# A change to a kernel

A Trainium2 kernel in raw Bass. Each change is traced through the code before it is run; then its result is given, and at the end why.

## The inputs

From the reference program:

~~~python
D_MODEL = 1024
BATCH = 1
SEQ = 256
DEPTH = 1
HEAD_DIM = 64
NSA_HEADS = 8
NSA_GROUPS = 2
NSA_HPG = NSA_HEADS // NSA_GROUPS
CMP_LEN = 32
CMP_STRIDE = 16
CMP_HIDDEN = 256
SEL_BLOCK = 64
SEL_TOPN = 16
WINDOW = 512
SB_HEADS = 8
Q_BLOCK = 128
ROPE_THETA = 10000.0
PEER_HEADS = 8
PEER_NKEYS = 128
PEER_N_EXPERTS = PEER_NKEYS * PEER_NKEYS
PEER_QDIM = 256
PEER_TOPK = 16
PEER_CHUNK = 128
EPS = 1e-6
NEG = -1e30
NSA_W = NSA_HEADS * HEAD_DIM
KV_W = NSA_GROUPS * HEAD_DIM
SB_W = SB_HEADS * HEAD_DIM
IN_WIDTH = NSA_W + 6 * KV_W + 3 * NSA_HEADS + 3 * SB_W + 2 * D_MODEL
kernel_name = "hybrid_nsa_stickbreaking_peer_block"
_drawn_inputs = setup_inputs
def setup_inputs(seed: int = 0) -> dict:
    key = jax.random.key(seed)
    ks = jax.random.split(key, 20)
    f = jnp.float32
    nrm = lambda k, shape, sc: jax.random.normal(k, shape, f) * sc
    L = DEPTH
    return {
        "x": nrm(ks[0], (BATCH, SEQ, D_MODEL), 1.0),
        "norm1_g": 1.0 + nrm(ks[1], (L, D_MODEL), 0.02),
        "w_in": nrm(ks[2], (L, D_MODEL, IN_WIDTH), D_MODEL ** -0.5),
        "q_norm_g": 1.0 + nrm(ks[3], (L, HEAD_DIM), 0.02),
        "k_norm_g": 1.0 + nrm(ks[4], (L, 3, HEAD_DIM), 0.02),
        "cmp_pos_k": nrm(ks[5], (L, CMP_LEN, HEAD_DIM), 0.1),
        "cmp_pos_v": nrm(ks[6], (L, CMP_LEN, HEAD_DIM), 0.1),
        "cmp_k_w1": nrm(ks[7], (L, CMP_LEN * HEAD_DIM, CMP_HIDDEN), (CMP_LEN * HEAD_DIM) ** -0.5),
        "cmp_k_w2": nrm(ks[8], (L, CMP_HIDDEN, HEAD_DIM), CMP_HIDDEN ** -0.5),
        "cmp_v_w1": nrm(ks[9], (L, CMP_LEN * HEAD_DIM, CMP_HIDDEN), (CMP_LEN * HEAD_DIM) ** -0.5),
        "cmp_v_w2": nrm(ks[10], (L, CMP_HIDDEN, HEAD_DIM), CMP_HIDDEN ** -0.5),
        "w_branch_nsa": nrm(ks[11], (L, NSA_W, D_MODEL), NSA_W ** -0.5),
        "w_branch_sb": nrm(ks[12], (L, SB_W, D_MODEL), SB_W ** -0.5),
        "w_out": nrm(ks[13], (L, D_MODEL, D_MODEL), D_MODEL ** -0.5),
        "norm2_g": 1.0 + nrm(ks[14], (L, D_MODEL), 0.02),
        "peer_w_query": nrm(ks[15], (L, D_MODEL, PEER_HEADS * PEER_QDIM), D_MODEL ** -0.5),
        "peer_subkeys": nrm(ks[16], (L, 2, PEER_NKEYS, PEER_QDIM // 2), (PEER_QDIM // 2) ** -0.5),
        "peer_u": nrm(ks[17], (L, PEER_N_EXPERTS, D_MODEL), D_MODEL ** -0.5),
        "peer_v": nrm(ks[18], (L, PEER_N_EXPERTS, D_MODEL), 0.5),
    }
def setup_inputs(seed=0):
    import zlib
    import numpy as np
    out = dict(_drawn_inputs(seed))
    spreads = {}
    factors = {'q_norm_g': 4.612, 'k_norm_g': 5.526, 'cmp_pos_k': 2.995}
    for name, (base, spread) in spreads.items():
        noise = np.random.default_rng([zlib.crc32(name.encode()), seed]).standard_normal(out[name].shape)
        drawn = base * np.exp(spread * noise) if base else spread * noise
        out[name] = __import__('jax').numpy.asarray(drawn.astype(out[name].dtype))
    for name, factor in factors.items():
        out[name] = (out[name] * factor).astype(out[name].dtype)
    return out
~~~

## The kernel

This version passes the check below. Parts that the changes do not touch are left out, as marked.

~~~python
from contextlib import ExitStack
import numpy as np
import concourse.bass as bass
from concourse import mybir
F32 = mybir.dt.float32
F32R = mybir.dt.float32r
U32 = mybir.dt.uint32
ALU = mybir.AluOpType
ACT = mybir.ActivationFunctionType
AXX = mybir.AxisListType.X
P = 128
D = 1024
T = 256
TB = T // P
KT = D // P
HD = 64
NH = 8
NG = 2
NC_ = (T - 32) // 16 + 1
CL = 32
CH = 256
TOPK = 16
NK = 128
NBLK = 128
EPS = 1e-6
NEG = -1e30
SCALE = 0.125
T_KC, T_VC = 0, 1
T_KV, T_Q = (2, 3, 4, 5), (10, 11, 12, 13)
T_W1 = (6, 7, 8, 9, 14, 15, 16, 17)
T_QSB, T_KSB = 18, 22
T_VSB = 26
T_GATE = 30
T_BR = 46
T_WQ = 62
N_PRE = 78
N_ALL = N_PRE + 2 * NBLK
RING = 4
SPLIT = 3
UNROLL = 12
WARM = 3
ROUTER = 62
NGRP = T // 4
HALF = NBLK // 2
EARLY = 7
TILES_KEYS, TILES_PAIRS = 14, 25
TILES_NUMBERS = ROUTER - 2 - TILES_KEYS - TILES_PAIRS
PARAMS = dict(g2=8, qg=64, kgc=64, kgs=128, posk=16, posv=16, w2k=128, w2v=128, subk=256, gw=192)
CONSTS = dict(cos=128, sin=128, cosc=64, sinc=64, tri=128, ones=128, mask=384 + 2 * NC_, msb=384, hasc=1, fold=32)
KEPT = dict(ident=128, iota=128, iota16=16, g1=8)
def offsets(table):
    out, at = {}, 0
    for k, n in table.items():
        out[k] = (at, n)
        at += n
    return out, at
PAR, NPAR = offsets(PARAMS)
CST, NCST = offsets(CONSTS)
KEP, NKEP = offsets(KEPT)
def build(nc, x_d, wpre_d, u_d, v_d, par_d, cst_d, kep_d, out_d):
    with ExitStack() as ctx:
        def sb(name, shape, dt=F32):
            return ctx.enter_context(nc.sbuf_tensor(name, shape, dt))
        def sem(name):
            return ctx.enter_context(nc.semaphore(name))
        bank = [ctx.enter_context(nc.psum_tensor(f"bank{i}", [P, 512], F32)) for i in range(8)]
        u_bank = (bank[5], bank[3], bank[4])
        q_bank = [(bank[a], bank[b]) for a, b in ((1, 2), (4, 5), (1, 2), (4, 5), (1, 2), (0, 3), (4, 5), (1, 2))]
        big = sb("big", [P, NBLK * T])
# ... lines 70 to 74 left out
        auxh = sb("auxh", [P, SPLIT * T], F32R)
        auxl = sb("auxl", [P, SPLIT * T], F32R)
        kep = sb("kep", [P, NKEP])
        eT = sb("eT", [P, 3, T])
        gw2 = sb("gw2", [P, T, 2], F32R)
        same = sb("same", [P, 2, 4, HALF])
        oneA = sb("oneA", [P, 2, 4, 2, HALF], F32R)
        gsum = sb("gsum", [P, HALF, 4])
        oneB = sb("oneB", [P, 2, 4, P], F32R)
        flatA, flatB = (oneA[:, :, :, :, :].rearrange("p q t r k -> p (q t r k)"),
                        oneB[:, :, :, :].rearrange("p q t k -> p (q t k)"))
        flatG = gw2[:, :, :].rearrange("p t r -> p (t r)")
        ohi = [flat[:, z * T:(z + 1) * T] for flat, n in ((flatB, 4), (auxh, 3), (flatG, 1)) for z in range(n)]
        olo = [flat[:, z * T:(z + 1) * T] for flat, n in ((flatA, 4), (auxl, 3)) for z in range(n)] + [flatG[:, T:2 * T]]
        out_parts = ((0, 4, flatB, flatA), (4, 3, auxh[:, :], auxl[:, :]), (7, 1, flatG[:, 0:T], flatG[:, T:2 * T]))
        mixh, mixl = xhi[:, 0:2, :], xlo[:, 0:2, :]
# ... lines 91 to 96 left out
        at = [0]
        def carve(n, start=None):
            if start is not None:
                at[0] = start
            a = at[0]
            at[0] += n
            assert at[0] <= NBLK * T
            return big[:, a:a + n]
# ... lines 105 to 107 left out
        def pv(k):
            a, n = PAR[k]
            return par[:, a:a + n]
        def cv_(k):
            a, n = CST[k]
            return cst[:, a:a + n]
        ident = kep[:, KEP["ident"][0]:KEP["ident"][0] + P]
        iota = kep[:, KEP["iota"][0]:KEP["iota"][0] + P]
        iota16 = kep[:, KEP["iota16"][0]:KEP["iota16"][0] + 16]
        g1 = kep[:, KEP["g1"][0]:KEP["g1"][0] + 8]
        xs = carve(TB * D).rearrange("p (b d) -> p b d", b=TB)
        st = carve(64)
        eps = carve(1)
        gcq, gsq = (carve(128).rearrange("p (b d) -> p b d", b=2) for _ in range(2))
        gck, gsk = (carve(256).rearrange("p (b s d) -> p b s d", b=2, s=2) for _ in range(2))
        gcc, gsc = carve(64), carve(64)
        nrm_at = at[0]
# ... lines 125 to 164 left out
        caf, cbf = carve(256), carve(256)
        i1f, i2f = carve(256), carve(256)
        gwt = carve(256)
        stg2 = [carve(256) for _ in range(2)]
        stg = [carve(256) for _ in range(4)]
        eqt = [[carve(256) for _ in range(2)] for _ in range(2)]
        key_at = tki.bitcast(U32)
        pair_row, pair_col = caf.bitcast(U32), cbf.bitcast(U32)
        smx = carve(32)
        rs2 = carve(2)
        assert at[0] <= NBLK * T
        loaded = [sem(f"tile_loaded{i}") for i in range(RING)]
        par_in = sem("par_in")
        cst_in = sem("cst_in")
        x0_in = [sem(f"x0_in{f}") for f in range(2)]
        x1_in = [sem(f"x1_in{f}") for f in range(2)]
        w1_in = [sem(f"w1_in{z}") for z in range(8)]
        kep_in = sem("kep_in")
        hi_done = sem("hi_done")
        lo_done = sem("lo_done")
        tile_used = sem("tile_used")
        dve_step = sem("dve_step")
        act_step = sem("act_step")
        N = {}
        def S(name):
            if name not in N:
                N[name] = sem(name)
            return N[name]
        def is_split(n):
            return n not in T_W1
        def splits(n):
            return n - sum(w < n for w in T_W1)
        def slot(n):
            return splits(n) % SPLIT
# ... lines 199 to 203 left out
        def branch_tile(i):
            return T_BR + max(2 * i - 1, 0)
        def out_tile(i):
            return T_BR + min(2 * i + 2, 15)
# ... lines 208 to 210 left out
        def each_tile(eng, count, body):
            steps = count // UNROLL
            if steps > 1:
                with eng.Fori(0, steps) as i:
                    for j in range(UNROLL):
                        body(i, j)
                for j in range(count - steps * UNROLL):
                    body(steps, j)
            else:
                for j in range(count):
                    body(0, j)
        block = ctx.enter_context(nc.Block())
        @block.sync
        def _(sp):
            for f in range(2):
                c = slice(f * 512, (f + 1) * 512)
                sp.dma_start(h[:, 0, c], x_d[0:P, c]).then_inc(x0_in[f], 16)
            for f in range(2):
                c = slice(f * 512, (f + 1) * 512)
                sp.dma_start(h[:, 1, c], x_d[P:2 * P, c]).then_inc(x1_in[f], 16)
            def load(slot, src):
                sp.dma_start(raw[:, slot, :], src).then_inc(loaded[slot], 16)
            load(0, wpre_d[0])
            load(1, wpre_d[1])
            sp.dma_start(par, par_d).then_inc(par_in, 16)
            load(2, wpre_d[2])
            sp.dma_start(cst, cst_d).then_inc(cst_in, 16)
            load(3, wpre_d[3])
            w1_between = {5: (0, 1), 10: (2,), 11: (3,), 12: (4, 5), 13: (6, 7)}
            for n in range(RING, T_QSB + RING):
                if is_split(n):
                    sp.wait_ge(lo_done, splits(n) - RING + 1)
                    load(splits(n) % RING, wpre_d[n])
                for z in w1_between.get(n, ()):
                    sp.dma_start(w1[:, z, :], wpre_d[T_W1[z]]).then_inc(w1_in[z], 16)
            def stream(src, first, at_, count):
                def one(i, j):
                    sp.wait_ge(lo_done, i * UNROLL + splits(first + at_ + j - RING + 1))
                    load(splits(first + at_ + j) % RING,
                         src[bass.ds(i * UNROLL + (at_ + j), 1)].rearrange("a p c -> (a p) c"))
                each_tile(sp, count, one)
            begin = T_QSB + RING
            stream(wpre_d, 0, begin, T_WQ + 8 - begin)
            sp.wait_ge(S("h_sum"), 2 * TB)
            for b in range(TB):
                sp.dma_start(out_d[b * P:(b + 1) * P, :], h[:, b, :]).then_inc(S("h_saved"), 16)
            stream(wpre_d, 0, T_WQ + 8, N_PRE - T_WQ - 8)
            stream(u_d, N_PRE, 0, NBLK)
            stream(v_d, N_PRE + NBLK, 0, HALF)
            sp.wait_ge(S("h_saved"), 16 * TB)
            sp.wait_ge(tile_used, N_PRE + NBLK + T // 32)
            for b in range(TB):
                sp.dma_start(h[:, b, :], out_d[b * P:(b + 1) * P, :]).then_inc(S("h_back"), 16)
            stream(v_d, N_PRE + NBLK, HALF, HALF)
            for z, (b, c, w) in enumerate(out_parts_v):
                sp.wait_ge(S("out_ready"), z + 1)
                sp.dma_start(out_d[b * P:(b + 1) * P, c:c + w], h[:, b, c:c + w]).then_inc(S("stored"), 16)
            sp.wait_ge(S("stored"), 16 * len(out_parts_v))
        @block.tensor
        def _(pe):
            def need(n):
                pe.wait_ge(hi_done, splits(n + 1))
                pe.wait_ge(lo_done, splits(n + 1))
            def tposed(n, out):
                need(n)
                s = slot(n)
                for k in range(KT):
# ... lines 278 to 281 left out
                    m = pe.matmul(out, wl, xh, start=False, stop=(k == KT - 1))
                m.then_inc(tile_used, 1)
            def two_tiles_x_high_first(n, out, low_out, m, out_m, low_out_m, x_ready, both_m=None):
                need(n)
                xx = [(xhi[:, k, :], xlo[:, k, :]) if n < T_WQ else (xqh[k], xql[k]) for k in range(KT)]
# ... lines 287 to 420 left out
            def qksb_tile(j):
                tposed(T_QSB + j, bank[(0, 3)[j // 2 % 2]][:, j % 2 * T:(j % 2 + 1) * T])
# ... lines 423 to 526 left out
            def log_sums(p):
                pe.wait_ge(S("l_masked"), p + 1)
                for i in range(2):
                    L = stick_l[:, i, :]
# ... lines 531 to 659 left out
            def u_tile(i, j, base):
                n, pair = N_PRE + base + j, (base + j) // 2
                if (base + j) % 2 == 0:
                    pe.wait_ge(S("bank45_read"), i * (UNROLL // 2) + (pair + NH - 2))
                loop_need(i, n)
                s = slot(n)
                out = u_bank[pair % 3][:, ((base + j) % 2) * T:((base + j) % 2 + 1) * T]
                for k in range(KT):
                    wh, wl = hi[:, s, k * P:(k + 1) * P], lo[:, s, k * P:(k + 1) * P]
                    pe.matmul(out, wh, xhi[:, k, :], start=(k == 0), stop=False)
                    pe.matmul(out, wh, xlo[:, k, :], start=False, stop=False)
                    m = pe.matmul(out, wl, xhi[:, k, :], start=False, stop=(k == KT - 1))
                m.then_inc(tile_used, 1)
            def g_group(i, j, base):
                g = base + j
                pe.wait_ge(S("oneA_ready"), i * UNROLL + (g + 1))
                pe.wait_ge(S("oneB_ready"), i * UNROLL + (g + 1))
                pe.wait_ge(S("bank67_read"), i * UNROLL + (g + 1))
                for t in range(4):
                    m = pe.matmul(bank[6 + g % 2][:, 2 * t * HALF:2 * (t + 1) * HALF], oneB[:, g % 2, t, :],
                                  oneA[:, g % 2, t, :, :], start=True, stop=True)
                m.then_inc(S("g_ready"), 1)
            pe.wait_ge(S("bank45_read"), NH - 1)
            pe.wait_ge(S("xn_lo"), KT)
            u_tile(0, 0, 0)
# ... lines 685 to 687 left out
            for w, src in enumerate((i1f, i2f)):
                for b in range(TB):
                    m = pe.transpose(bank[6][:, w * T + b * P:w * T + (b + 1) * P], src[:, b * P:(b + 1) * P], ident)
            m.then_inc(S("keysT"), 1)
            pe.wait_ge(S("router"), 1)
            for b in range(TB):
                m = pe.transpose(bank[7][:, b * P:(b + 1) * P], gwt[:, b * P:(b + 1) * P], ident)
            m.then_inc(S("routerT"), 1)
            for j in range(ROUTER, HALF):
                u_tile(0, j, 0)
            def g_and_u(i, j):
                g_group(i, j, 0)
                u_tile(i, j, HALF)
            each_tile(pe, NGRP, g_and_u)
            g_group(0, 0, NGRP)
            def v_tile(i, j, base, first=False, parts=None):
                n = V0 + base + j
                s, z = slot(n), n % SPLIT
                loop_need(i, n)
                if parts is None:
                    pe.wait_ge(S("wlo_done"), i * UNROLL + (base + j + 1))
                for b in range(TB):
                    if parts is not None:
                        pe.wait_ge(S("wlo_done" if b else "wlo_tokens"), base + j + 1 if b else parts)
                    c0 = z * T + b * P
                    wh, wl = auxh[:, c0:c0 + P], auxl[:, c0:c0 + P]
                    three = ((wh, hi), (wh, lo), (wl, hi))
                    for st_, (a_, w_) in enumerate(three):
                        for f in range(2):
                            m = pe.matmul(bank[2 * b + f][:, :], a_, w_[:, s, f * 512:(f + 1) * 512],
                                          start=(first and st_ == 0), stop=False, skip_group_check=True)
                m.then_inc(tile_used, 1)
            def last_two():
                for b, c, w in out_parts_v:
                    for j in (NBLK - 2, NBLK - 1):
                        n = V0 + j
                        s, z = slot(n), n % SPLIT
                        if (b, c) == (0, 0):
                            loop_need(0, n)
                            pe.wait_ge(S("wlo_done"), j + 1)
                        c0 = z * T + b * P
                        wh, wl = auxh[:, c0:c0 + P], auxl[:, c0:c0 + P]
                        for st_, (a_, w_) in enumerate(((wh, hi), (wh, lo), (wl, hi))):
                            m = pe.matmul(bank[2 * b + c // 512][:, c % 512:c % 512 + w], a_, w_[:, s, c:c + w],
                                          start=False, stop=(j == NBLK - 1 and st_ == 2), skip_group_check=True)
                    m.then_inc(S("sum_ready"), 1)
            def g_and_v(i, j):
                g_group(i, j, NGRP + 1)
                v_tile(i, j, 1)
            v_tile(0, 0, 0, first=True, parts=1)
            each_tile(pe, NGRP - 1, g_and_v)
            v_tile(0, 0, HALF, parts=2)
            each_tile(pe, HALF - 3, lambda i, j: v_tile(i, j, HALF + 1))
            last_two()
        @block.scalar
        def _(act):
            own = [0]
            def link(ins):
                own[0] += 1
                ins.then_inc(act_step, 1)
                act.wait_ge(act_step, own[0])
            def split_hi(n):
                act.wait_ge(loaded[splits(n) % RING], 16 * (splits(n) // RING + 1))
                if n >= SPLIT:
                    act.wait_ge(tile_used, slot_user(n) + 1)
                act.activation(hi[:, slot(n), :], raw[:, splits(n) % RING, :], ACT.Copy).then_inc(hi_done, 1)
            def squares(b):
                act.activation(xs[:, b, :], h[:, b, :], ACT.Square, accum_out=st[:, b:b + 1]).then_inc(S("sq"), 1)
# ... lines 756 to 759 left out
            def x_hi(k, which):
                act.wait_ge(S("xT_ready"), (which * KT + k) // 2 + 1)
                act.activation(xhi[:, k, :] if which == 0 else xqh[k], bank[4 + k // 2][:, (k % 2) * T:(k % 2 + 1) * T],
                               ACT.Copy, scale=(g1 if which == 0 else pv("g2"))[:, k:k + 1]).then_inc(S("xhi_ready"), 1)
            def xn_hi(k):
                act.wait_ge(S("xn"), k + 1)
                act.activation(xhi[:, k, :], xn[:, k % 2, :], ACT.Copy).then_inc(S("xn_hi"), 1)
            LN_EXP, GELU = "natural_log_exp_and_others", "gelu_apprx_tanh_and_others"
# ... lines 768 to 978 left out
            def loop_hi(i, n):
                act.wait_ge(loaded[splits(n) % RING], i * (16 * (UNROLL // RING)) + 16 * (splits(n) // RING + 1))
                act.wait_ge(tile_used, i * UNROLL + (n - SPLIT + 1))
                act.activation(hi[:, slot(n), :], raw[:, splits(n) % RING, :], ACT.Copy).then_inc(hi_done, 1)
            def gelu_pair(i, j, base):
                if (base + j) % 2:
                    act.wait_ge(tile_used, i * UNROLL + (N_PRE + base + j + 1))
                    act.activation(big[:, bass.ds(i * (UNROLL * T) + (base + j - 1) * T, 2 * T)],
                                   u_bank[(base + j) // 2 % 3][:, :], ACT.Gelu_apprx_tanh).then_inc(S("bank45_read"), 1)
            def squares_b(i, j, base):
                g = base + j
                if g >= 2:
                    act.wait_ge(S("g_ready"), i * UNROLL + (g - 1))
                for t in range(4):
                    i2 = eT[:, 1, bass.ds(i * (4 * UNROLL) + (4 * (g % NGRP) + t), 1)]
                    m = act.activation(oneB[:, g % 2, t, :], iota, ACT.Square, bias=i2, scale=-1.0)
                m.then_inc(S("dist_sq"), 1)
            def relu_b(i, j, base):
                g = base + j
                act.wait_ge(S("dist_sq"), i * UNROLL + (g + 1))
                act.activation(oneB[:, g % 2, :, :], oneB[:, g % 2, :, :].bitcast(F32), ACT.Relu, bias=1.0,
                               scale=-1.0).then_inc(S("oneB_ready"), 1)
            def w_hi(i, b):
                s = (V0 + b) % SPLIT
                act.activation(auxh[:, s * T:(s + 1) * T], big[:, bass.ds(i * (UNROLL * T) + b * T, T)],
                               ACT.Copy).then_inc(S("whi_done"), 1)
            def w_hi_tokens(b, tb, done):
                c0 = (V0 + b) % SPLIT * T + tb * P
                act.activation(auxh[:, c0:c0 + P], big[:, b * T + tb * P:b * T + (tb + 1) * P],
                               ACT.Copy).then_inc(S(done), 1)
# ... lines 1009 to 1011 left out
            def u_step_g(i, j):
                squares_b(i, j, 2)
                loop_hi(i, N_PRE + HALF + j + SPLIT)
                relu_b(i, j, 2)
                gelu_pair(i, j, HALF)
# ... lines 1017 to 1034 left out
                relu_b(0, j - ROUTER, 0)
                gelu_pair(0, j, 0)
            each_tile(act, HALF - 2, u_step_g)
            act.wait_ge(S("weighed"), 1 + NGRP // 2)
            w_hi_tokens(0, 0, "whi_tokens")
            loop_hi(0, N_PRE + 2 * HALF - 2 + SPLIT)
            squares_b(0, 0, NGRP)
            relu_b(0, 0, NGRP)
            act.wait_ge(S("weighed"), 1 + NGRP)
            w_hi_tokens(0, 1, "whi_done")
            for b in range(1, SPLIT - 1):
                w_hi(0, b)
            squares_b(0, 1, NGRP)
            relu_b(0, 1, NGRP)
            gelu_pair(0, HALF - 1, HALF)
            loop_hi(0, N_PRE + NBLK - 1 + SPLIT)
            def v_step_g(i, j):
                squares_b(i, j, NGRP + 2)
                w_hi(i, j + SPLIT - 1)
                relu_b(i, j, NGRP + 2)
                loop_hi(i, V0 + j + SPLIT)
            def v_step(i, j):
                loop_hi(i, V0 + HALF + j + SPLIT)
                w_hi(i, HALF + j + SPLIT)
            each_tile(act, HALF - SPLIT, v_step_g)
            squares_b(0, HALF - 1, NGRP)
            w_hi(0, HALF - 1)
            relu_b(0, HALF - 1, NGRP)
            loop_hi(0, V0 + HALF)
            loop_hi(0, V0 + HALF + 1)
            act.wait_ge(S("weighed"), 1 + NGRP + NGRP // 2)
            w_hi_tokens(HALF, 0, "whi_tokens")
            act.wait_ge(S("weighed"), 1 + 2 * NGRP)
            w_hi_tokens(HALF, 1, "whi_done")
            w_hi(0, HALF + 1)
            loop_hi(0, V0 + HALF + 2)
            w_hi(0, HALF + 2)
            each_tile(act, HALF - SPLIT, v_step)
        @block.vector
        def _(dve):
            own = [0]
            def link(ins):
                own[0] += 1
                ins.then_inc(dve_step, 1)
                dve.wait_ge(dve_step, own[0])
            def split_lo(n):
                dve.wait_ge(hi_done, splits(n + 1))
                dve.tensor_tensor(lo[:, slot(n), :], raw[:, splits(n) % RING, :], hi[:, slot(n), :].bitcast(F32),
                                  ALU.subtract).then_inc(lo_done, 1)
            def sharpen(v, y, t):
                link(dve.tensor_tensor(t, y, y, ALU.mult))
# ... lines 1086 to 1088 left out
            def var(ssq, v, y, n):
                link(dve.tensor_scalar(v, ssq, 1.0 / n, EPS, ALU.mult, ALU.add))
                dve.tensor_copy(y, v).then_inc(S("var"), 1)
            def norm_block(b):
                v, y, t = (st[:, c + b:c + b + 1] for c in (2, 8, 4))
                first, second = (st[:, 6 + 10 * b + f:7 + 10 * b + f] for f in range(2))
                dve.wait_ge(S("sq_half"), 2 * b + 1)
                dve.tensor_scalar(st[:, 12 + b:13 + b], first, 1.0 / D, EPS, ALU.mult, ALU.add).then_inc(S("part"), 1)
                dve.wait_ge(S("sq_half"), 2 * b + 2)
                dve.wait_ge(S("part"), b + 1)
# ... lines 1099 to 1181 left out
            def heads(ap_, nh):
                return ap_.rearrange("p (a d) -> p a d", a=nh)
            def per_slot(tab, p_, rep):
                return tab.unsqueeze(2).broadcast_to([p_, tab.shape[1], rep, HD])
# ... lines 1186 to 1236 left out
                       [heads(qrot[:, b, :], 8)], S("qrot") if b else None)
                if b == 0:
                    split_lo(21)
            dve.wait_ge(S("qrot"), 1)
            for n in range(22, 25):
                split_lo(n)
            dve.wait_ge(S("sqk"), 3)
            link(dve.tensor_reduce(st[0:NC_, 26:28], heads(nrm_c[0:NC_, :], 2), AXX, ALU.add))
            var(st[0:NC_, 26:28], st[0:NC_, 26:28], st[0:NC_, 24:26], HD)
            dve.wait_ge(S("rs"), 3)
            sharpen(st[0:NC_, 26:28], st[0:NC_, 24:26], st[0:NC_, 28:30])
            n, a_, b_ = (heads(z[0:NC_, 0:P], 2) for z in (nrm_n, nrm_q, nrm_b))
            kd = kcd[0:NC_, :].rearrange("p (g c) -> p g c", g=2)
# ... lines 1250 to 1389 left out
            def loop_lo(i, n):
                dve.wait_ge(hi_done, i * UNROLL + splits(n + 1))
                dve.tensor_tensor(lo[:, slot(n), :], raw[:, splits(n) % RING, :], hi[:, slot(n), :].bitcast(F32),
                                  ALU.subtract).then_inc(lo_done, 1)
# ... lines 1394 to 1450 left out
            def sum_picked(c):
                dve.wait_ge(S("picked"), 2 * (c + 1))
                for side, dst in enumerate((i1f, i2f)):
                    dve.tensor_reduce(dst[:, c * 16:c * 16 + 16], eq[c % 2][side], AXX, ALU.add).then_inc(S("key_numbers"), 1)
            for c in range(16):
                if c >= 2:
# ... lines 1457 to 1466 left out
            cv3 = cval.rearrange("p (c k) -> p c k", k=16)
            g3 = gwt.rearrange("p (c k) -> p c k", k=16)
            dve.tensor_tensor(g3, cv3, cv3[:, :, 0:1].broadcast_to([P, 16, 16]), ALU.subtract).then_inc(S("router_d"), 1)
            dve.wait_ge(S("router_exp"), 1)
            link(dve.tensor_reduce(smx[:, 0:16], g3, AXX, ALU.add))
            link(dve.reciprocal(smx[:, 16:32], smx[:, 0:16]))
            dve.tensor_tensor(g3, g3, smx[:, 16:32].unsqueeze(2).broadcast_to([P, 16, 16]), ALU.mult).then_inc(S("router"), 1)
            dve.wait_ge(S("keysT"), 1)
            dve.tensor_copy(eT[:, 0:2, :], bank[6][:, :].rearrange("p (w t) -> p w t", w=2)).then_inc(S("bank67_read"), 1)
            dve.wait_ge(S("bank67_read"), 1)
            by_block = big[:, :].rearrange("p (e t) -> p e t", t=T)
            def keys_equal(i, j, base):
                g = base + j
                e0 = 0 if g < NGRP else HALF
                if g >= 2:
                    dve.wait_ge(S("oneA_ready"), i * UNROLL + (g - 1))
                i1 = eT[:, 0, bass.ds(i * (4 * UNROLL) + 4 * (g % NGRP), 4)].unsqueeze(2).broadcast_to([P, 4, HALF])
                dve.tensor_tensor(same[:, g % 2, :, :], iota[:, e0:e0 + HALF].unsqueeze(1).broadcast_to([P, 4, HALF]),
                                  i1, ALU.is_equal).then_inc(S("same"), 1)
            def rows_a(i, j, base):
                g = base + j
                dve.wait_ge(S("same"), i * UNROLL + (g + 1))
                eq_ = same[:, g % 2, :, :].unsqueeze(2).broadcast_to([P, 4, 2, HALF])
                w_ = gw2[:, bass.ds(i * (4 * UNROLL) + 4 * (g % NGRP), 4), :].bitcast(F32)
                dve.tensor_tensor(oneA[:, g % 2, :, :, :], eq_, w_.unsqueeze(3).broadcast_to([P, 4, 2, HALF]),
                                  ALU.mult).then_inc(S("oneA_ready"), 1)
            def add_parts(i, j, base):
                g = base + j
                dve.wait_ge(S("g_ready"), i * UNROLL + (g + 1))
                dve.wait_ge(S("weighed"), i * UNROLL + (g + 1))
                parts = bank[6 + g % 2][:, :].rearrange("p (t r e) -> p e t r", t=4, r=2)
                dve.tensor_reduce(gsum[:, :, :], parts, AXX, ALU.add).then_inc(S("bank67_read"), 1)
            def weigh(i, j, base):
                g = base + j
                e0 = 0 if g < NGRP else HALF
                dve.wait_ge(S("bank67_read"), i * UNROLL + (g + 3))
                w4 = by_block[:, e0:e0 + HALF, bass.ds(i * (4 * UNROLL) + 4 * (g % NGRP), 4)]
                dve.tensor_tensor(w4, gsum[:, :, :], w4, ALU.mult).then_inc(S("weighed"), 1)
# ... lines 1505 to 1516 left out
            for j in range(ROUTER + 1, HALF):
                loop_lo(0, N_PRE + j + SPLIT)
            dve.wait_ge(S("bank45_read"), NH + HALF // 2)
            dve.tensor_copy(gsum[:, 0, 0:1], eT[:, 2, 0:1]).then_inc(S("weighed"), 1)
            def group_step(i, j, base, keys=True, rows=True):
                add_parts(i, j, base)
                if keys:
                    keys_equal(i, j, base + 3)
                weigh(i, j, base)
                if rows:
                    rows_a(i, j, base + 2)
            def u_step_g(i, j):
                group_step(i, j, 0)
                loop_lo(i, N_PRE + HALF + j + SPLIT)
            each_tile(dve, NGRP - 4, u_step_g)
            for j in range(NGRP - 4, NGRP - 1):
                u_step_g(0, j)
            group_step(0, NGRP - 1, 0)
            V0 = N_PRE + NBLK
            add_parts(0, 0, NGRP)
            keys_equal(0, 0, NGRP + 3)
            dve.wait_ge(S("bank45_read"), NH + NBLK // 2)
            weigh(0, 0, NGRP)
            rows_a(0, 0, NGRP + 2)
            loop_lo(0, N_PRE + NBLK - 1 + SPLIT)
            def v_step_g(i, j):
                group_step(i, j, NGRP + 1)
                loop_lo(i, V0 + j + SPLIT)
            each_tile(dve, NGRP - 4, v_step_g)
            for j in range(NGRP - 4, NGRP - 1):
                group_step(0, j, NGRP + 1, keys=False, rows=j == NGRP - 4)
                loop_lo(0, V0 + j + SPLIT)
            loop_lo(0, V0 + NGRP - 1 + SPLIT)
            each_tile(dve, HALF - SPLIT, lambda i, j: loop_lo(i, V0 + HALF + j + SPLIT))
            dve.wait_ge(S("h_back"), 16 * TB)
            for z, (b, c, w) in enumerate(out_parts_v):
                dve.wait_ge(S("sum_ready"), z + 1)
                dve.tensor_tensor(h[:, b, c:c + w], h[:, b, c:c + w], bank[2 * b + c // 512][:, c % 512:c % 512 + w],
                                  ALU.add).then_inc(S("out_ready"), 1)
        @block.gpsimd
        def _(pool):
            msb = cv_("msb").unsqueeze(1).broadcast_to([P, 2, 384])
            for p in range(4):
                if p:
                    pool.wait_ge(S("z_read"), p + 1)
                    pool.wait_ge(S("after"), p)
                    pool.tensor_tensor(stick_l, stick_x, msb, ALU.mult).then_inc(S("l_masked"), 1)
                pool.wait_ge(S("x_exp"), p + 1)
                if p:
                    pool.wait_ge(S("osb"), p)
                pool.tensor_tensor(stick_a, stick_x, msb, ALU.mult).then_inc(S("a_ready"), 1)
            def xn_lo(k):
                pool.wait_ge(S("xn_hi"), k + 1)
                pool.tensor_tensor(xlo[:, k, :], xn[:, k % 2, :], xhi[:, k, :].bitcast(F32),
                                   ALU.subtract).then_inc(S("xn_lo"), 1)
            pool.wait_ge(S("rB"), 1)
            for k in range(KT):
                if k >= 2:
                    pool.wait_ge(S("xn_lo"), k - 1)
                pool.tensor_tensor(xn[:, k % 2, :], xqh[k].bitcast(F32), xql[k].bitcast(F32), ALU.add).then_inc(S("xn_sum"), 1)
                if k:
                    xn_lo(k - 1)
                pool.wait_ge(S("xn_sum"), k + 1)
                pool.tensor_tensor(xn[:, k % 2, :], xn[:, k % 2, :], rB, ALU.mult).then_inc(S("xn"), 1)
            xn_lo(KT - 1)
            pool.wait_ge(S("keys_chosen"), 1)
            for c in range(16):
                if c >= 4:
                    pool.wait_ge(S("pairs_chosen"), c - 3)
                s1 = tkv[:, c * 32:c * 32 + 16].unsqueeze(2).broadcast_to([P, 16, 16])
                s2 = tkv[:, c * 32 + 16:c * 32 + 32].unsqueeze(1).broadcast_to([P, 16, 16])
                pool.tensor_tensor(stg[c % 4].rearrange("p (a b) -> p a b", a=16), s1, s2,
                                   ALU.add).then_inc(S("pair_sums"), 1)
            for c in range(16):
                for side in range(2):
                    pool.wait_ge(S("placed"), 2 * c + side + 1)
                    e3 = eqt[c % 2][side].rearrange("p (k a) -> p k a", k=16)
                    at_ = c * 32 + 16 * side
                    pool.tensor_tensor(e3, e3, tki[:, at_:at_ + 16].unsqueeze(1).broadcast_to([P, 16, 16]),
                                       ALU.mult).then_inc(S("picked"), 1)
            V0 = N_PRE + NBLK
            def w_lo(i, b):
                s = (V0 + b) % SPLIT
                pool.wait_ge(S("whi_done"), i * UNROLL + (b + 1))
                pool.tensor_tensor(auxl[:, s * T:(s + 1) * T], big[:, bass.ds(i * (UNROLL * T) + b * T, T)],
                                   auxh[:, s * T:(s + 1) * T].bitcast(F32), ALU.subtract).then_inc(S("wlo_done"), 1)
            def w_lo_tokens(b, tb, ready, count, done):
                pool.wait_ge(S(ready), count)
                c0 = (V0 + b) % SPLIT * T + tb * P
                pool.tensor_tensor(auxl[:, c0:c0 + P], big[:, b * T + tb * P:b * T + (tb + 1) * P],
                                   auxh[:, c0:c0 + P].bitcast(F32), ALU.subtract).then_inc(S(done), 1)
            def w_lo_behind_rows(i, j):
                pool.wait_ge(S("oneA_ready"), i * UNROLL + (NGRP + SPLIT + j + 1))
                w_lo(i, SPLIT + j)
            w_lo_tokens(0, 0, "whi_tokens", 1, "wlo_tokens")
            w_lo_tokens(0, 1, "whi_done", 1, "wlo_done")
            for b in range(1, SPLIT):
                w_lo(0, b)
            each_tile(pool, HALF - SPLIT, w_lo_behind_rows)
            w_lo_tokens(HALF, 0, "whi_tokens", 2, "wlo_tokens")
            w_lo_tokens(HALF, 1, "whi_done", HALF + 1, "wlo_done")
            each_tile(pool, HALF - 1, lambda i, j: w_lo(i, HALF + 1 + j))
    return nc
def lay_out(a):
    f = np.float32
    win = a["w_in"][0]
    col = {}
    at = 0
# ... lines 1625 to 1629 left out
    def stationary(w):
        return w.reshape(KT, P, -1, P).transpose(2, 1, 0, 3).reshape(-1, P, 1024)
    def moving(w):
        return w.reshape(4, 2, P, 512).transpose(0, 2, 1, 3).reshape(4, P, 1024)
    def compress(w):
        return w.reshape(4, 4, P, CH).transpose(0, 2, 1, 3).reshape(4, P, 1024)
# ... lines 1636 to 1653 left out
    def put(name, x):
        at, n = PAR[name]
        par[:, at:at + n] = x
# ... lines 1657 to 1667 left out
def constants():
    f = np.float32
    cst, kep = np.zeros((P, NCST), f), np.zeros((P, NKEP), f)
    def put(name, x):
        at, n = CST[name]
        cst[:, at:at + n] = x
# ... lines 1674 to 1693 left out
    put("msb", np.concatenate([strict, np.ones((P, P)), strict], 1))
    put("hasc", np.where(r >= CL - 1, 1.0, 0.0))
    put("fold", np.where(r % 32 == np.arange(32)[None], 1.0, 0.0))
    kep[:, KEP["ident"][0]:KEP["ident"][0] + P] = np.eye(P)
    kep[:, KEP["iota"][0]:KEP["iota"][0] + P] = k
    kep[:, KEP["iota16"][0]:KEP["iota16"][0] + 16] = np.arange(16)[None]
    return cst, kep
def kernel(**inputs):
    import concourse.bacc as bacc
    from concourse.bass_utils import run_bass_kernel_spmd
    a = {k: np.asarray(v) for k, v in inputs.items()}
    wpre, u, v, par = lay_out(a)
    cst, kep = constants()
    kep[:, KEP["g1"][0]:KEP["g1"][0] + 8] = a["norm1_g"][0].reshape(KT, P).T
    arrays = dict(x_d=np.ascontiguousarray(a["x"][0]), wpre_d=wpre, u_d=u, v_d=v, par_d=par, cst_d=cst, kep_d=kep)
    nc = bacc.Bacc("TRN2", target_bir_lowering=False, num_devices=1)
    args = [nc.dram_tensor(k, x.shape, mybir.dt.from_np(x.dtype), kind="ExternalInput").ap() for k, x in arrays.items()]
    args.append(nc.dram_tensor("out_d", (T, D), F32, kind="ExternalOutput").ap())
    build(nc, *args)
    r = run_bass_kernel_spmd(nc, [arrays], core_ids=[0])
    return r.results[0]["out_d"].reshape(1, T, D)
~~~

## The check

Each version is built for the chip and then run in the instruction-level simulator with its race detector on. The run must end, and the outputs must be finite and agree with the reference within bounds. A version can fail by a data race, a semaphore race, a deadlock, NaN or inf, wrong values, a read of memory that it has not written, or a refusal by the build. The simulator fills memory that was never written with NaN and refuses most reads of bytes that still belong to an earlier tile.

## Change 1, to the kernel above

~~~diff
--- before.py
+++ after.py
@@ -42,12 +42,13 @@
 ROUTER = 62
 NGRP = T // 4
 HALF = NBLK // 2
+GRING = 4
 EARLY = 7
 TILES_KEYS, TILES_PAIRS = 14, 25
 TILES_NUMBERS = ROUTER - 2 - TILES_KEYS - TILES_PAIRS
 PARAMS = dict(g2=8, qg=64, kgc=64, kgs=128, posk=16, posv=16, w2k=128, w2v=128, subk=256, gw=192)
 CONSTS = dict(cos=128, sin=128, cosc=64, sinc=64, tri=128, ones=128, mask=384 + 2 * NC_, msb=384, hasc=1, fold=32)
-KEPT = dict(ident=128, iota=128, iota16=16, g1=8)
+KEPT = dict(ident=128, iota=128, iota16=16, g1=8, tok=2)
 def offsets(table):
     out, at = {}, 0
     for k, n in table.items():
@@ -81,6 +82,12 @@
         oneA = sb("oneA", [P, 2, 4, 2, HALF], F32R)
         gsum = sb("gsum", [P, HALF, 4])
         oneB = sb("oneB", [P, 2, 4, P], F32R)
+        chosen_w = sb("chosen_w", [P, 2 * P])
+        chosen_at = sb("chosen_at", [P, 2 * P], U32)
+        gring = sb("gring", [P, GRING, T])
+        gate_d = nc.dram_tensor("gate_d", (NBLK * P * T, 1), F32, kind="Internal").ap()
+        gate_tiles = gate_d.rearrange("(e p t) o -> e p (t o)", e=NBLK, p=P)
+        gate_fours = gate_d.rearrange("(z e p t) o -> z p e (t o)", z=NBLK // 4, e=4, p=P)
         flatA, flatB = (oneA[:, :, :, :, :].rearrange("p q t r k -> p (q t r k)"),
                         oneB[:, :, :, :].rearrange("p q t k -> p (q t k)"))
         flatG = gw2[:, :, :].rearrange("p t r -> p (t r)")
@@ -115,6 +122,7 @@
         iota = kep[:, KEP["iota"][0]:KEP["iota"][0] + P]
         iota16 = kep[:, KEP["iota16"][0]:KEP["iota16"][0] + 16]
         g1 = kep[:, KEP["g1"][0]:KEP["g1"][0] + 8]
+        tok_at = kep[:, KEP["tok"][0]:KEP["tok"][0] + 2]
         xs = carve(TB * D).rearrange("p (b d) -> p b d", b=TB)
         st = carve(64)
         eps = carve(1)
@@ -172,7 +180,8 @@
         pair_row, pair_col = caf.bitcast(U32), cbf.bitcast(U32)
         smx = carve(32)
         rs2 = carve(2)
-        assert at[0] <= NBLK * T
+        assert at[0] <= (NBLK - 1) * T
+        nought = carve(T, start=(NBLK - 1) * T)
         loaded = [sem(f"tile_loaded{i}") for i in range(RING)]
         par_in = sem("par_in")
         cst_in = sem("cst_in")
@@ -180,6 +189,8 @@
         x1_in = [sem(f"x1_in{f}") for f in range(2)]
         w1_in = [sem(f"w1_in{z}") for z in range(8)]
         kep_in = sem("kep_in")
+        gate_in = [sem(f"gate_in{z}") for z in range(GRING)]
+        scattered = [sem(f"scattered{b}") for b in range(TB)]
         hi_done = sem("hi_done")
         lo_done = sem("lo_done")
         tile_used = sem("tile_used")
@@ -261,7 +272,21 @@
             sp.wait_ge(tile_used, N_PRE + NBLK + T // 32)
             for b in range(TB):
                 sp.dma_start(h[:, b, :], out_d[b * P:(b + 1) * P, :]).then_inc(S("h_back"), 16)
-            stream(v_d, N_PRE + NBLK, HALF, HALF)
+            for b in range(TB):
+                sp.wait_ge(scattered[b], 16 * 16 * NH)
+            def v_and_gates(i, j):
+                sp.wait_ge(lo_done, i * UNROLL + splits(N_PRE + NBLK + HALF + j - RING + 1))
+                load(splits(N_PRE + NBLK + HALF + j) % RING,
+                     v_d[bass.ds(i * UNROLL + (HALF + j), 1)].rearrange("a p c -> (a p) c"))
+                sp.wait_ge(S("gated"), i * UNROLL + (j + 1))
+                sp.dma_start(gring[:, j % GRING, :], gate_tiles[bass.ds(i * UNROLL + (HALF + GRING + j), 1)].rearrange(
+                    "a p t -> (a p) t")).then_inc(gate_in[j % GRING], 16)
+            for m in range(GRING):
+                sp.dma_start(gring[:, m, :], gate_tiles[HALF + m]).then_inc(gate_in[m], 16)
+            each_tile(sp, HALF - GRING, v_and_gates)
+            for m in range(HALF - GRING, HALF):
+                sp.wait_ge(lo_done, splits(N_PRE + NBLK + HALF + m - RING + 1))
+                load(splits(N_PRE + NBLK + HALF + m) % RING, v_d[HALF + m])
             for z, (b, c, w) in enumerate(out_parts_v):
                 sp.wait_ge(S("out_ready"), z + 1)
                 sp.dma_start(out_d[b * P:(b + 1) * P, c:c + w], h[:, b, c:c + w]).then_inc(S("stored"), 16)
@@ -691,7 +716,7 @@
             m.then_inc(S("keysT"), 1)
             pe.wait_ge(S("router"), 1)
             for b in range(TB):
-                m = pe.transpose(bank[7][:, b * P:(b + 1) * P], gwt[:, b * P:(b + 1) * P], ident)
+                m = pe.transpose(bank[7][:, b * P:(b + 1) * P], chosen_w[:, b * P:(b + 1) * P], ident)
             m.then_inc(S("routerT"), 1)
             for j in range(ROUTER, HALF):
                 u_tile(0, j, 0)
@@ -699,7 +724,6 @@
                 g_group(i, j, 0)
                 u_tile(i, j, HALF)
             each_tile(pe, NGRP, g_and_u)
-            g_group(0, 0, NGRP)
             def v_tile(i, j, base, first=False, parts=None):
                 n = V0 + base + j
                 s, z = slot(n), n % SPLIT
@@ -731,13 +755,8 @@
                             m = pe.matmul(bank[2 * b + c // 512][:, c % 512:c % 512 + w], a_, w_[:, s, c:c + w],
                                           start=False, stop=(j == NBLK - 1 and st_ == 2), skip_group_check=True)
                     m.then_inc(S("sum_ready"), 1)
-            def g_and_v(i, j):
-                g_group(i, j, NGRP + 1)
-                v_tile(i, j, 1)
             v_tile(0, 0, 0, first=True, parts=1)
-            each_tile(pe, NGRP - 1, g_and_v)
-            v_tile(0, 0, HALF, parts=2)
-            each_tile(pe, HALF - 3, lambda i, j: v_tile(i, j, HALF + 1))
+            each_tile(pe, NBLK - 3, lambda i, j: v_tile(i, j, 1))
             last_two()
         @block.scalar
         def _(act):
@@ -1038,38 +1057,30 @@
             act.wait_ge(S("weighed"), 1 + NGRP // 2)
             w_hi_tokens(0, 0, "whi_tokens")
             loop_hi(0, N_PRE + 2 * HALF - 2 + SPLIT)
-            squares_b(0, 0, NGRP)
-            relu_b(0, 0, NGRP)
             act.wait_ge(S("weighed"), 1 + NGRP)
             w_hi_tokens(0, 1, "whi_done")
             for b in range(1, SPLIT - 1):
                 w_hi(0, b)
-            squares_b(0, 1, NGRP)
-            relu_b(0, 1, NGRP)
             gelu_pair(0, HALF - 1, HALF)
             loop_hi(0, N_PRE + NBLK - 1 + SPLIT)
-            def v_step_g(i, j):
-                squares_b(i, j, NGRP + 2)
+            def v_step_weighed(i, j):
                 w_hi(i, j + SPLIT - 1)
-                relu_b(i, j, NGRP + 2)
                 loop_hi(i, V0 + j + SPLIT)
-            def v_step(i, j):
+            def w_hi_gated(i, m):
+                act.wait_ge(S("gated"), i * UNROLL + (m + 1))
+                w_hi(i, HALF + m)
+            def v_step_gated(i, j):
                 loop_hi(i, V0 + HALF + j + SPLIT)
-                w_hi(i, HALF + j + SPLIT)
-            each_tile(act, HALF - SPLIT, v_step_g)
-            squares_b(0, HALF - 1, NGRP)
+                w_hi_gated(i, j + SPLIT)
+            each_tile(act, HALF - SPLIT, v_step_weighed)
             w_hi(0, HALF - 1)
-            relu_b(0, HALF - 1, NGRP)
             loop_hi(0, V0 + HALF)
             loop_hi(0, V0 + HALF + 1)
-            act.wait_ge(S("weighed"), 1 + NGRP + NGRP // 2)
-            w_hi_tokens(HALF, 0, "whi_tokens")
-            act.wait_ge(S("weighed"), 1 + 2 * NGRP)
-            w_hi_tokens(HALF, 1, "whi_done")
-            w_hi(0, HALF + 1)
+            w_hi_gated(0, 0)
+            w_hi_gated(0, 1)
             loop_hi(0, V0 + HALF + 2)
-            w_hi(0, HALF + 2)
-            each_tile(act, HALF - SPLIT, v_step)
+            w_hi_gated(0, 2)
+            each_tile(act, HALF - SPLIT, v_step_gated)
         @block.vector
         def _(dve):
             own = [0]
@@ -1240,6 +1251,8 @@
             dve.wait_ge(S("qrot"), 1)
             for n in range(22, 25):
                 split_lo(n)
+            dve.wait_ge(tile_used, T_W1[7] + 1)
+            dve.memset(nought, 0.0).then_inc(S("nought"), 1)
             dve.wait_ge(S("sqk"), 3)
             link(dve.tensor_reduce(st[0:NC_, 26:28], heads(nrm_c[0:NC_, :], 2), AXX, ALU.add))
             var(st[0:NC_, 26:28], st[0:NC_, 26:28], st[0:NC_, 24:26], HD)
@@ -1470,7 +1483,14 @@
             dve.wait_ge(S("router_exp"), 1)
             link(dve.tensor_reduce(smx[:, 0:16], g3, AXX, ALU.add))
             link(dve.reciprocal(smx[:, 16:32], smx[:, 0:16]))
-            dve.tensor_tensor(g3, g3, smx[:, 16:32].unsqueeze(2).broadcast_to([P, 16, 16]), ALU.mult).then_inc(S("router"), 1)
+            dve.tensor_tensor(chosen_w[:, :].rearrange("p (c k) -> p c k", k=16), g3,
+                              smx[:, 16:32].unsqueeze(2).broadcast_to([P, 16, 16]), ALU.mult).then_inc(S("router"), 1)
+            dve.wait_ge(S("cleared"), 16 * (HALF // 4))
+            link(dve.scalar_tensor_tensor(caf, i1f, 128.0, i2f, ALU.mult, ALU.add))
+            for b in range(TB):
+                m = dve.tensor_scalar(chosen_at[:, b * P:(b + 1) * P], caf[:, b * P:(b + 1) * P], float(T),
+                                      tok_at[:, b:b + 1], ALU.mult, ALU.add)
+            m.then_inc(S("chosen"), 1)
             dve.wait_ge(S("keysT"), 1)
             dve.tensor_copy(eT[:, 0:2, :], bank[6][:, :].rearrange("p (w t) -> p w t", w=2)).then_inc(S("bank67_read"), 1)
             dve.wait_ge(S("bank67_read"), 1)
@@ -1530,24 +1550,51 @@
                 loop_lo(i, N_PRE + HALF + j + SPLIT)
             each_tile(dve, NGRP - 4, u_step_g)
             for j in range(NGRP - 4, NGRP - 1):
-                u_step_g(0, j)
-            group_step(0, NGRP - 1, 0)
+                group_step(0, j, 0, keys=j + 3 < NGRP, rows=j + 2 < NGRP)
+                loop_lo(0, N_PRE + HALF + j + SPLIT)
+            group_step(0, NGRP - 1, 0, keys=False, rows=False)
             V0 = N_PRE + NBLK
-            add_parts(0, 0, NGRP)
-            keys_equal(0, 0, NGRP + 3)
+            def w_lo(i, b):
+                s = (V0 + b) % SPLIT
+                dve.wait_ge(S("whi_done"), i * UNROLL + (b + 1))
+                dve.tensor_tensor(auxl[:, s * T:(s + 1) * T], big[:, bass.ds(i * (UNROLL * T) + b * T, T)],
+                                  auxh[:, s * T:(s + 1) * T].bitcast(F32), ALU.subtract).then_inc(S("wlo_done"), 1)
+            def w_lo_tokens(b, tb, ready, count, done):
+                dve.wait_ge(S(ready), count)
+                c0 = (V0 + b) % SPLIT * T + tb * P
+                dve.tensor_tensor(auxl[:, c0:c0 + P], big[:, b * T + tb * P:b * T + (tb + 1) * P],
+                                  auxh[:, c0:c0 + P].bitcast(F32), ALU.subtract).then_inc(S(done), 1)
+            def gate_block(i, m):
+                dve.wait_ge(gate_in[m % GRING], i * (16 * (UNROLL // GRING)) + 16 * (m // GRING + 1))
+                of_block = big[:, bass.ds(i * (UNROLL * T) + (HALF + m) * T, T)]
+                dve.tensor_tensor(of_block, of_block, gring[:, m % GRING, :], ALU.mult).then_inc(S("gated"), 1)
+            w_lo_tokens(0, 0, "whi_tokens", 1, "wlo_tokens")
+            w_lo_tokens(0, 1, "whi_done", 1, "wlo_done")
+            loop_lo(0, N_PRE + NBLK - 1 + SPLIT)
+            w_lo(0, 1)
+            def v_step_weighed(i, j):
+                w_lo(i, j + SPLIT - 1)
+                loop_lo(i, V0 + j + SPLIT)
+            each_tile(dve, HALF - SPLIT, v_step_weighed)
             dve.wait_ge(S("bank45_read"), NH + NBLK // 2)
-            weigh(0, 0, NGRP)
-            rows_a(0, 0, NGRP + 2)
-            loop_lo(0, N_PRE + NBLK - 1 + SPLIT)
-            def v_step_g(i, j):
-                group_step(i, j, NGRP + 1)
-                loop_lo(i, V0 + j + SPLIT)
-            each_tile(dve, NGRP - 4, v_step_g)
-            for j in range(NGRP - 4, NGRP - 1):
-                group_step(0, j, NGRP + 1, keys=False, rows=j == NGRP - 4)
-                loop_lo(0, V0 + j + SPLIT)
-            loop_lo(0, V0 + NGRP - 1 + SPLIT)
-            each_tile(dve, HALF - SPLIT, lambda i, j: loop_lo(i, V0 + HALF + j + SPLIT))
+            gate_block(0, 0)
+            gate_block(0, 1)
+            w_lo(0, HALF - 1)
+            loop_lo(0, V0 + HALF)
+            loop_lo(0, V0 + HALF + 1)
+            gate_block(0, 2)
+            gate_block(0, 3)
+            w_lo(0, HALF)
+            w_lo(0, HALF + 1)
+            loop_lo(0, V0 + HALF + 2)
+            w_lo(0, HALF + 2)
+            def v_step_gated(i, j):
+                loop_lo(i, V0 + HALF + j + SPLIT)
+                gate_block(i, j + GRING)
+                w_lo(i, HALF + j + SPLIT)
+            each_tile(dve, HALF - GRING, v_step_gated)
+            loop_lo(0, V0 + NBLK - 1)
+            w_lo(0, NBLK - 1)
             dve.wait_ge(S("h_back"), 16 * TB)
             for z, (b, c, w) in enumerate(out_parts_v):
                 dve.wait_ge(S("sum_ready"), z + 1)
@@ -1555,6 +1602,12 @@
                                   ALU.add).then_inc(S("out_ready"), 1)
         @block.gpsimd
         def _(pool):
+            def clear(z):
+                pool.dma_start(gate_fours[HALF // 4 + z], nought.unsqueeze(1).broadcast_to([P, 4, T])).then_inc(S("cleared"), 16)
+            pool.wait_ge(S("nought"), 1)
+            for z in range(4):
+                pool.wait_ge(lo_done, splits(T_KSB + 2 * z))
+                clear(z)
             msb = cv_("msb").unsqueeze(1).broadcast_to([P, 2, 384])
             for p in range(4):
                 if p:
@@ -1565,6 +1618,8 @@
                 if p:
                     pool.wait_ge(S("osb"), p)
                 pool.tensor_tensor(stick_a, stick_x, msb, ALU.mult).then_inc(S("a_ready"), 1)
+                for z in range(3):
+                    clear(4 + 3 * p + z)
             def xn_lo(k):
                 pool.wait_ge(S("xn_hi"), k + 1)
                 pool.tensor_tensor(xlo[:, k, :], xn[:, k % 2, :], xhi[:, k, :].bitcast(F32),
@@ -1594,28 +1649,16 @@
                     at_ = c * 32 + 16 * side
                     pool.tensor_tensor(e3, e3, tki[:, at_:at_ + 16].unsqueeze(1).broadcast_to([P, 16, 16]),
                                        ALU.mult).then_inc(S("picked"), 1)
-            V0 = N_PRE + NBLK
-            def w_lo(i, b):
-                s = (V0 + b) % SPLIT
-                pool.wait_ge(S("whi_done"), i * UNROLL + (b + 1))
-                pool.tensor_tensor(auxl[:, s * T:(s + 1) * T], big[:, bass.ds(i * (UNROLL * T) + b * T, T)],
-                                   auxh[:, s * T:(s + 1) * T].bitcast(F32), ALU.subtract).then_inc(S("wlo_done"), 1)
-            def w_lo_tokens(b, tb, ready, count, done):
-                pool.wait_ge(S(ready), count)
-                c0 = (V0 + b) % SPLIT * T + tb * P
-                pool.tensor_tensor(auxl[:, c0:c0 + P], big[:, b * T + tb * P:b * T + (tb + 1) * P],
-                                   auxh[:, c0:c0 + P].bitcast(F32), ALU.subtract).then_inc(S(done), 1)
-            def w_lo_behind_rows(i, j):
-                pool.wait_ge(S("oneA_ready"), i * UNROLL + (NGRP + SPLIT + j + 1))
-                w_lo(i, SPLIT + j)
-            w_lo_tokens(0, 0, "whi_tokens", 1, "wlo_tokens")
-            w_lo_tokens(0, 1, "whi_done", 1, "wlo_done")
-            for b in range(1, SPLIT):
-                w_lo(0, b)
-            each_tile(pool, HALF - SPLIT, w_lo_behind_rows)
-            w_lo_tokens(HALF, 0, "whi_tokens", 2, "wlo_tokens")
-            w_lo_tokens(HALF, 1, "whi_done", HALF + 1, "wlo_done")
-            each_tile(pool, HALF - 1, lambda i, j: w_lo(i, HALF + 1 + j))
+            pool.wait_ge(S("chosen"), 1)
+            pool.wait_ge(S("router"), 1)
+            for h_ in range(NH):
+                for b in range(TB):
+                    if h_:
+                        pool.wait_ge(scattered[b], 16 * 16 * h_)
+                    for k in range(16):
+                        c = (b * NH + h_) * 16 + k
+                        pool.indirect_dma_start(gate_d, bass.IndirectOffsetOnAxis(chosen_at[:, c:c + 1], 0),
+                                                chosen_w[:, c:c + 1], None, compute_op=ALU.add).then_inc(scattered[b], 16)
     return nc
 def lay_out(a):
     f = np.float32
@@ -1697,6 +1740,7 @@
     kep[:, KEP["ident"][0]:KEP["ident"][0] + P] = np.eye(P)
     kep[:, KEP["iota"][0]:KEP["iota"][0] + P] = k
     kep[:, KEP["iota16"][0]:KEP["iota16"][0] + 16] = np.arange(16)[None]
+    kep[:, KEP["tok"][0]:KEP["tok"][0] + 2] = r + P * np.arange(2)[None]
     return cst, kep
 def kernel(**inputs):
     import concourse.bacc as bacc
@@ -1706,7 +1750,7 @@
     cst, kep = constants()
     kep[:, KEP["g1"][0]:KEP["g1"][0] + 8] = a["norm1_g"][0].reshape(KT, P).T
     arrays = dict(x_d=np.ascontiguousarray(a["x"][0]), wpre_d=wpre, u_d=u, v_d=v, par_d=par, cst_d=cst, kep_d=kep)
-    nc = bacc.Bacc("TRN2", target_bir_lowering=False, num_devices=1)
+    nc = bacc.Bacc("TRN2", target_bir_lowering=False, num_devices=1, dynamic_dma_scratch_size=8192)
     args = [nc.dram_tensor(k, x.shape, mybir.dt.from_np(x.dtype), kind="ExternalInput").ap() for k, x in arrays.items()]
     args.append(nc.dram_tensor("out_d", (T, D), F32, kind="ExternalOutput").ap())
     build(nc, *args)
~~~

### Trace

1. Hunks in order.
- Constants: `GRING = 4`; `KEPT` gains `tok=2`.
- Buffers: `chosen_w`, `chosen_at` (U32) and `gring` in SBUF; internal DRAM `gate_d` with views `gate_tiles` and `gate_fours`.
- `tok_at`; `nought`, the last 256 columns of `big`; a tighter assert.
- Semaphores `gate_in[4]`, `scattered[2]`; also `cleared`, `nought`, `gated`, `chosen`.
- SP: second-half v loads interleave with gate loads into `gring`.
- PE: transposes `chosen_w`; g groups 64..127 go; v tiles 1..125 form one loop.
- ACT: `squares_b`/`relu_b` for groups 64 and up go; `w_hi_gated` waits `gated`.
- DVE: memset of `nought`, `chosen_w`, `chosen_at`, no second g pass, `w_lo` moved here from Pool, `gate_block`.
- Pool: 16 clears, 256 accumulating scatters.
- Host: `tok`; `dynamic_dma_scratch_size=8192`.

2. Space. Growth per partition is 1024 + 1024 + 4096 + 8 = 6152 bytes. The Trainium skill's SBUF page gives a 16 KiB scratch carveout; a setting of 8192 frees 8192 if 16 KiB was the default. The net is then smaller. Whether the smaller ring suffices for the scatters is not shown; the descriptor space has no printed sum.

3. Does the scatter address match the consumer? `caf` = 128·i1 + i2, then times 256 plus `tok_at` = r + 128b. `gate_tiles` is "(e p t)", so e = i1, p = i2, t = token, which matches `keys_equal` on i1 against blocks and `squares_b` on i2 against partitions. The maximum is 128·128·256 − 1 = 4194303, below 2^24, exact in fp32 and within `gate_d`. Column c = (b·8 + h)·16 + k agrees with the 128-column transposes per b.

4. Who writes the operands? `caf` is written under `link` and read after. `i1f`, `i2f` come from earlier DVE reductions; later linked DVE instructions on the strict FIFO have completed before this read. `chosen_w` increments `router`, `chosen_at` increments `chosen`, and Pool waits for both. `tok_at` is part of `kep`, loaded with `ident`. The U32 output holds exact integers.

5. Are `caf` and `i1f` overwritten early by gelu in `big`? The eT copy from `keysT` follows `chosen` in DVE order, and the PE g groups need `oneA_ready`, later still. ACT's gelu for tiles 62 and 63 follows `relu_b(0, j - ROUTER, 0)`, which uses eT; ACT's wait for eT is in left-out lines. Nothing printed contradicts the order.

6. `nought`. The memset follows `tile_used` 18, the last W1 tile. Other uses of those columns in left-out carves cannot be checked. Readers are the clears. DVE waits `cleared` ≥ 16·16 = 256; clears number 4 + 4·3 = 16, each 16, so only the full total passes. Gelu writes block 127 after PE u tile 127, behind g group 63, which needs DVE past that wait. The overwrite is ordered.

7. Clear coverage. `gate_fours[HALF // 4 + z]` gives z-indices 16..31, thus blocks 64..127. Scatters go to every i1, blocks 0..63 included. Those accumulate onto DRAM that was never written. Are they consumed? SP reads `gate_tiles[HALF + m]` and `HALF + GRING + j`, j up to 59: blocks 64..127 only. The unwritten half therefore reaches no output. An accumulating DMA does read its destination, so NaN sums land in blocks 0..63; whether the simulator objects to that internal read is unknown. This remains the main exposure.

8. Scatter collisions. Within one DMA the 128 partitions are 128 tokens, so addresses are unique. Across k, one head's 16 chosen pairs differ. Across b, tokens differ. Across heads the same expert may recur, and `pool.wait_ge(scattered[b], 16 * 16 * h_)` holds head h until all 16·h earlier DMAs for that b have landed; none of head h's increments can fill that count. The skill's DMA page warns that an accumulate is not held against another of the same bytes; no two in flight share bytes. A detector that took the whole of `gate_d` per scatter would object, but the real addresses are disjoint.

9. Scatter to gate read. SP waits `scattered[b]` ≥ 16·16·8 = 2048 for both b, the exact total, before the first `gring` load.

10. `gring` counts. SP loops 60 = 5 trips of 12, no remainder. Refill of block 4 waits `gated` 1; slot j % 4. DVE waits, for m = j + 4: trip 0, m=4 wants 32; trip 1, m=4 stands for block 16, wanting 48 + 32 = 80, the fifth load of slot 0. Last: i=4, m=15 wants 192 + 64 = 256, the sixteenth load. All agree, and `gated` orders the refill after the read.

11. Can SP and DVE block each other? SP's load of tile V0+64+m follows `gated` ≥ m. DVE gates 0,1 before `loop_lo(V0+64)`; before `loop_lo(V0+66)` it needs `gated` 2, available; in the loop, `loop_lo(V0+67+j)` needs `gated` j+3 while j+4 blocks are gated. `gate_block(j+4)` needs SP's trip j, which needs `gated` j+1 and tile V0+60+j split. No cycle. First-half v loads precede the `scattered` wait, so tiles to V0+63 are free of it.

12. ACT and DVE handoff. `whi_done` is 1 after the second half of block 0, then b+1 after `w_hi(b)`; gated m gives 65+m, ending at 128. DVE's `w_lo` covers 0, 1, then 2..62 (61 trips: 5·12 + 1), 63, 64, 65, 66, 67..126, 127. PE waits `wlo_done` 2..126, then 127 and 128. `w_hi(j+2)` overwrites the slot of tile j−1, and the previous `loop_hi(V0+j+2)` waited for that tile. For `w_hi_gated(0)`, `loop_hi(V0+64)` covers tile V0+61. `w_lo` inherits the order through `whi_done`.

13. Removed g pass. DVE keys run to 62 in the loop, then 63 at j=60; rows reach 61, 62, 63. `weighed` ends at 65, exactly ACT's final wait. Gelu of the second half precedes the gate through `bank45_read` ≥ 72. The first v tile writes banks 2 and 3 only after `wlo_done` 1, which follows ACT's read of pair 61 in bank 3.

14. Pool pacing. Clears wait for `lo_done` at splits(22), (24), (26), (28), before p=0. Whether DVE splits tile 27 before needing the first `a_ready` lies in left-out lines, so no cycle can be shown.

15. Weighing: every consumed count, slot and address agrees. The riskiest access is the accumulating scatter into `gate_d`, closed for its consumers by the clears with `cleared` 256 and by the `scattered` waits. What remains is the accumulate onto unwritten blocks 0..63, possibly reported as NaN or an unwritten read, and conservative race detection on the scatters. A pass is forecast with moderate confidence.

Verdict before the run: it passes the check (chance of passing: 57 in 100).

### Result

The version passed the check. It also gave the right result on a Trainium2 chip.

## Why change 1 passed

A near version failed with a data race:

~~~text
RaceCondition: Single-core race (core 0)
WRITE(big) without proper synchronization with prior op READ(big) that updates cleared to 256, but this WRITE only waited on cleared >= 240. The prior op is SDMA packets on SWDGE queue 0 (qPoolDynamic) engines 0,1,2,3,4,5,6,7,8,9,10,11,12,13,14,15 (#15 on engine 0).
Prior Instruction I-8221 :  PL DMACopy out=[dt.float32@gate_d_set+4063232:[[256, 128], [32768, 4], [1, 256]]] in=[dt.float32@big_set+32512:[[32768, 128], [0, 4], [1, 256]]] queue=qPoolDynamic mode=Copy oob_is_err=True cce_op=AluOpType.bypass single_packet=False ant_dge_precooked=False  update:S[cleared]+=16
[cut]
~~~

From that version to this one:

~~~diff
--- before.py
+++ after.py
@@ -1486,4 +1486,5 @@
             dve.tensor_tensor(chosen_w[:, :].rearrange("p (c k) -> p c k", k=16), g3,
                               smx[:, 16:32].unsqueeze(2).broadcast_to([P, 16, 16]), ALU.mult).then_inc(S("router"), 1)
+            dve.wait_ge(S("cleared"), 16 * (HALF // 4))
             link(dve.scalar_tensor_tensor(caf, i1f, 128.0, i2f, ALU.mult, ALU.add))
             for b in range(TB):
@@ -1651,5 +1652,4 @@
             pool.wait_ge(S("chosen"), 1)
             pool.wait_ge(S("router"), 1)
-            pool.wait_ge(S("cleared"), 16 * (HALF // 4))
             for h_ in range(NH):
                 for b in range(TB):
~~~

The place most easily broken is `nought`, the last 256 columns of `big` (block 127). All 16 clears read it by DMA, and the last pair's gelu later overwrites it.

The rule is from the Trainium skill's DMA page: only the full semaphore count shows that a DMA is done. Here that is 16 · 16 = 256, and `dve.wait_ge(S("cleared"), 16 * (HALF // 4))` asks for it.

From the code, that DVE wait precedes `keys_equal` and `rows_a`. PE's g group 63 needs `oneA_ready` 64, u tile 127 is issued behind it, and the gelu waits for that tile's `tile_used`. The overwrite is therefore ordered after every clear. The same wait precedes `chosen`, so the scatters also follow the clears.

The near version had the wait on Pool, just before the scatters. Clears and scatters stayed ordered, but nothing carried 256 to ACT before the last pair's gelu. Its message names the read: `big_set+32512` = 127 · 256, going to `gate_d_set+4063232` = 124 · 128 · 256, the sixteenth clear. The WRITE is unnamed. Likely it is the gelu of blocks 126 and 127; the next write there, `gate_block`, is ordered behind `scattered`. How the detector credited 240 is not visible.

The trace in hindsight. The forecast was right. Step 6 decided it: it followed `cleared` 256 through DVE, g group 63 and u tile 127 to the gelu, the very order whose loss failed the near version. Step 15 ranked the scatters as the riskiest access instead, though the near failure lay in the clears' source.

No step's conclusion is false, but two details are wrong. In step 5, `relu_b` reads `oneB`, not `eT`; it is `squares_b`, whose `dist_sq` `relu_b` waits for, that reads `eT`. In step 11, "follows `gated` ≥ m" holds only up to m = 60, since the last three v loads follow only `gated` 60; this does not add a cycle.

The pass settles step 2 (the build fits with the 8192 scratch setting), the step 7 and 8 doubts (no complaint about accumulating onto unwritten blocks 0..63, nor about the scatters) and step 14 (no cycle in the simulator). The chip's right result is separate evidence. Steps 5, 6 and 14 leaned partly on left-out lines; step 2 assumed the default scratch size.

To carry over. When a DMA source is carved from a buffer that a later instruction overwrites, trace the full completion count of the last DMA to that writer's engine; a wait that only protects the DMA's destination does not order the reuse of its source.
